# A change to a kernel

A Trainium2 kernel in Tile. Each change is traced through the code before it is run; then its result is given, and at the end why.

## The inputs

From the reference program:

~~~python
D_MODEL = 1024
BATCH = 1
SEQ = 256
DEPTH = 2
GRID_W = 64
CTX_LEN = 256
EPS = 1e-6
ROPE_BASE = 10000.0
ATTN_BLOCK = 128
A_HEADS = 4
A_DK = 128
A_DV = 128
A_WIDTH = A_HEADS * A_DK
HGRN_CHUNK = 16
B_HEADS = 4
B_HALF = 64
B_DV = 2 * B_HALF
B_WIDTH = B_HEADS * B_DV
EVEN_IN = 5 * A_WIDTH + 3 * B_WIDTH
C_HEADS = 16
C_KV_HEADS = 4
C_HEAD_DIM = 64
C_WINDOW = 128
ODD_IN = (C_HEADS + 2 * C_KV_HEADS) * C_HEAD_DIM
N_EXPERTS = 16
N_GROUPS = 4
EXPERTS_PER_GROUP = N_EXPERTS // N_GROUPS
TOP_K = 2
D_EXPERT = 1024
MOE_BLOCK = 128
N_EVEN = (DEPTH + 1) // 2
N_ODD = DEPTH // 2
F32 = jnp.float32
DEPTH_2 = 1
F_GROUP_W = 128
F_WIDTH = D_MODEL // 2
F_GROUPS = F_WIDTH // F_GROUP_W
D_INNER = (3 * D_MODEL) // 2
SSD_HEAD_DIM = 64
SSD_HEADS = D_INNER // SSD_HEAD_DIM
SSD_GROUPS = 4
D_STATE = 128
CONV_W = 3
CHUNK = 128
CONV_CH = D_INNER + 2 * SSD_GROUPS * D_STATE
N_BRANCH = 2
P_IN = F_WIDTH + D_INNER + CONV_CH + 2 * SSD_HEADS + N_BRANCH * D_MODEL
EC_FACTOR = 2
def setup_inputs(seed=0):
    out = dict(first_inputs(seed))
    for name, value in second_inputs(seed + 1).items():
        if name != "x":
            out[name + "_2"] = value
    return out
def setup_inputs(seed=0):
    import zlib
    import numpy as np
    out = dict(_drawn_inputs(seed))
    spreads = {}
    factors = {'hgrn_lb_logits': 3.872,
     'hgrn_onorm_g': 3.215,
     'swa_sink': 8.0,
     'norm_ffn_post_2': 4.029,
     'd_skip_2': 2.953}
    for name, (base, spread) in spreads.items():
        noise = np.random.default_rng([zlib.crc32(name.encode()), seed]).standard_normal(out[name].shape)
        drawn = base * np.exp(spread * noise) if base else spread * noise
        out[name] = __import__('jax').numpy.asarray(drawn.astype(out[name].dtype))
    for name, factor in factors.items():
        out[name] = (out[name] * factor).astype(out[name].dtype)
    return out
~~~

## The kernel

This version passes the check below. Parts that the changes do not touch are left out, as marked.

~~~python
import math
from contextlib import ExitStack
import concourse.bass as bass
import concourse.tile as tile
from concourse import mybir
F = mybir.dt.float32
FR = mybir.dt.float32r
BF = mybir.dt.bfloat16
I32 = mybir.dt.int32
U8 = mybir.dt.uint8
AF = mybir.ActivationFunctionType
OP = mybir.AluOpType
AX = mybir.AxisListType
D = 1024
KT = 8
NEG = -1.0e30
class Pack:
    def __init__(self):
        self.off, self.n, self.parts = {}, 0, []
    def add(self, name, a):
        a = a.reshape(128, -1)
        self.off[name] = (self.n, a.shape[1])
        self.n += a.shape[1]
        self.parts.append(a)
    def array(self):
        import numpy as np
        return np.ascontiguousarray(np.concatenate(self.parts, axis=1).astype(np.float32, copy=False))
def pack_params(inp):
# ... lines 29 to 35 left out
    def onrows(v):
        v = np.asarray(v).reshape(-1, 1)
        return np.concatenate([v, np.zeros((128 - v.shape[0], 1), v.dtype)], axis=0)
    p = Pack()
    p.add("cT", np.stack([cols(inp["c"]), cols(inp["c_ctx"])], axis=2))
    p.add("c2T", np.stack([cols(inp["c_2"]), cols(inp["c_ctx_2"])], axis=2))
# ... lines 42 to 57 left out
    p.add("convw", cw.transpose(2, 0, 1))
    p.add("convb", cols(inp["conv_b_2"][0]))
    p.add("ssdn", cols(inp["ssd_norm_2"][0]))
    p.add("bgate", cols(inp["b_gate_2"][0].reshape(-1)))
    p.add("dskip", cols(np.repeat(np.asarray(inp["d_skip_2"][0]), 64)))
# ... lines 63 to 68 stand in the diff
    i = np.arange(128)
    p = Pack()
    p.add("id", np.eye(128))
    rot = np.zeros((128, 128))
    for m in range(128):
# ... lines 74 to 79 left out
    t = np.arange(256)
    inv = (f(1.0) / (f(10000.0) ** (np.arange(0, 32, 2, dtype=f) / f(32)))).astype(f)
    ar = ((t // 64).astype(f)[:, None] * inv).astype(f)
    ac = ((t % 64).astype(f)[:, None] * inv).astype(f)
    ang = np.concatenate([ar, ar, ac, ac], axis=-1).astype(np.float64).T
    p.add("cos", np.concatenate([np.cos(ang)] * 2, axis=0))
    p.add("sin", np.concatenate([np.sin(ang)] * 2, axis=0))
# ... lines 87 to 91 left out
    q = np.arange(256)
# ... lines 93 to 100 left out
    p.add("cs", np.concatenate([np.cos(w), np.sin(w)], axis=1))
# ... lines 102 to 105 left out
    p.add("e24", (i[:, None] % 32 == np.arange(24)[None, :]) & (i[:, None] < 96))
    p.add("stk", ((i[:, None] % 32) == np.arange(16)[None, :]))
    p.add("grp", i[:, None] == 32 * np.arange(4)[None, :])
    p.add("e16", np.broadcast_to(np.arange(16), (128, 16)))
    p.add("d4", np.broadcast_to(4 - np.arange(4), (128, 4)))
    lane = i[:, None] + 128 * np.arange(4)[None, :]
    p.add("lane", np.concatenate([lane, lane + 512], axis=1))
# ... lines 113 to 119 stand in the diff
    out = {}
    for part, names in CONST_PARTS.items():
        q = Pack()
        for n in names:
            o, w = p.off[n]
            i = list(p.off).index(n)
            q.add(n, p.parts[i])
        out[part] = q
    return out
CONST_PARTS = {
    "con": ["id", "e24", "trif", "trib", "stk", "grp", "e16", "d4", "lane", "slot32"],
# ... lines 131 to 135 left out
    "slots": ["slot256", "slotp"],
}
def level_masks():
    import numpy as np
    i = np.arange(128)
# ... lines 141 to 151 left out
class Weights:
    def __init__(self, tiles, per):
        self.tiles, self.per = tiles, per
    def __call__(self, k, i, j):
        return self.tiles[k // self.per][:, k % self.per, i:j]
class Ahead:
    def __init__(self, k, W, seq):
        self.k, self.W, self.seq, self.w, self.next = k, W, list(seq), {}, None
    def prepare(self):
        self.next = None
        if self.seq and self.seq[0]:
            c0, n, m = self.seq[0]
            if c0 not in self.w:
                self.w[c0] = self.k.wcols(self.W, c0, n)
            self.next = self.k.parts(self.w[c0], m)
# ... lines 167 to 175 left out
class K:
    def __init__(self, tc, A, poff, coff, probe, stop):
        self.tc, self.nc, self.A = tc, tc.nc, A
# ... lines 179 to 185 left out
    def C(self, name):
        if name == "ones":
            return self.ones
        for part, off in self.coff.items():
            if name in off:
                o, n = off[name]
                return self.cons[part][:, o:o + n]
# ... lines 193 to 196 left out
    def ps(self, n=512, name="ps"):
        t = self.psum.tile([128, 512], F, name="ps")
        return t[:, :n] if n != 512 else t
# ... lines 200 to 219 left out
    def end_phase(self, keep=False):
# ... lines 221 to 232 left out
    def u4(self, name="u4"):
        return self.big[1024].tile([128, 1024], F, tag="u4", name=name)
    def u3(self, name="u3"):
        return self.big[768].tile([128, 768], F, tag="u3", name=name)
    def u2(self, name="u2"):
        return self.big[512].tile([128, 512], F, tag="u2", name=name)
    def x4(self, name="x"):
        return self.xp.tile([128, 1024], F, tag="x", name=name)
    def sm(self, n, dt=F, name="sm"):
        w = 32 if n <= 32 else 64 if n <= 64 else 128
        return self.smalls[w].tile([128, n], dt, tag=f"s{w}", name=name)
    def keep(self, n, name, dt=F):
        return self.const.tile([128, n], dt, name=name)
# ... lines 246 to 249 left out
    def copy(self, out, in_, eng=None):
        if eng is None:
            self.flip ^= 1
            eng = "v" if self.flip else "s"
        if eng == "v":
            self.nc.vector.tensor_copy(out, in_)
        else:
            self.nc.scalar.activation(out, in_, AF.Copy)
    def ts(self, out, a, s1, s2=None, op0=OP.mult, op1=None):
        if s2 is None:
            self.nc.vector.tensor_scalar(out, a, s1, None, op0=op0)
        else:
            self.nc.vector.tensor_scalar(out, a, s1, s2, op0=op0, op1=op1 or OP.add)
    def tt(self, out, a, b, op):
        self.nc.vector.tensor_tensor(out, a, b, op=op)
    def mul(self, out, a, b):
        self.tt(out, a, b, OP.mult)
    def add(self, out, a, b):
        self.tt(out, a, b, OP.add)
    def stt(self, out, a, s, b, op0, op1):
        self.nc.vector.scalar_tensor_tensor(out, a, s, b, op0=op0, op1=op1)
# ... lines 271 to 277 left out
        tiles = []
# ... lines 279 to 284 left out
    def wrows(self, src, r0=0, n=1024, pairs=False):
        tiles = []
        for j in range(n // 256):
            t = self.wtile(2, 1024)
            part = src[r0 + 256 * j:r0 + 256 * j + 256]
            self.nc.sync.dma_start(t, part.rearrange("(p k) n -> p k n" if pairs else "(k p) n -> p k n", p=128))
            tiles.append(t)
        return Weights(tiles, 2)
    def chosen(self, e, *W):
        loads, (i,) = self.nc.values_load_multi_w_load_instructions(
            e, engines=[mybir.EngineType.SP], min_val=0, max_val=15,
            skip_runtime_bounds_check_because="the places of 16 experts are a permutation, made on the chip")
        for load in loads:
            self.tc.keep_in_program_order(load)
        return [w[bass.ds(i, 1)].rearrange("a d f -> (a d) f") for w in W]
# ... lines 300 to 308 left out
        self.nc.vector.tensor_scalar(i, x.bitcast(I32), 1, None, op0=OP.logical_shift_right)
# ... lines 310 to 332 left out
    def square(self, acc, views, j, nt, scale=None, eng=None):
# ... lines 334 to 344 left out
        for b in range(n // 128):
            self.nc.tensor.matmul(acc[32 * b:32 * b + 32, 0:128], self.C("ones")[:, 0:32],
                                  s[:, b * 128:(b + 1) * 128], start=(j == 0), stop=(j == nt - 1),
                                  tile_position=(0, 32 * b))
# ... lines 349 to 356 left out
    def rms_steps(self, cols, width, acc=None):
# ... lines 358 to 376 left out
        self.ts(t, t, 1.0, op0=OP.add)
# ... lines 378 to 381 left out
        for _ in self.gemv_steps(*a):
            pass
    def gemv_steps(self, src, cs, bias, modT, chunks):
        for n in chunks:
            w = self.wcols(src, n * 512)
            pg = self.ps(128)
            for kt in range(KT):
                for g in range(4):
                    self.nc.tensor.matmul(pg[32 * g:32 * g + 32, :], cs[:, kt, :],
                                          w(kt, g * 128, (g + 1) * 128),
                                          start=(kt == 0), stop=(kt == KT - 1),
                                          tile_position=(0, 32 * g))
# ... lines 394 to 402 left out
    def coef(self, modT, g, m, name):
# ... lines 404 to 413 left out
        for kt in range(KT):
# ... lines 415 to 470 left out
        self.nc.vector.tensor_reduce(ms, s, axis=AX.X, op=OP.add)
# ... lines 472 to 478 left out
    def normed(self, X, diag, a, c, out):
        for m in range(KT):
# ... lines 481 to 483 left out
            hi, lo, v = out(m)
# ... lines 485 to 498 left out
    def shift_rows(self, S, i, t=None):
# ... lines 500 to 503 left out
    def normmod(self, parts, A, S, rp=None):
# ... lines 505 to 507 left out
        per = 1024 // n
# ... lines 509 to 518 left out
    def first_norm(self, parts, cs, mod):
        acc = self.ps(128)
# ... lines 521 to 530 left out
        A = self.keep(16, "a0").rearrange("p (k i) -> p k i", i=2)
        h = [[], []]
        for half in range(2):
# ... lines 534 to 539 left out
            for j in (4 * half, 4 * half + 2):
# ... lines 541 to 548 left out
                hi, lo = (self.u4(n).rearrange("p (k n) -> p k n", k=2) for n in ("hh", "hl"))
# ... lines 550 to 590 left out
    def even(self, hT, fill):
        W = self.A["even_w_in"][0]
# ... lines 593 to 596 left out
        first = {"fwd": 512, "bwd": 1024, "q": 0, "v": 1536, "aq": 2560, "ak": 3072, "av": 3584, "g": 2048}
        order = [(n, h) for h in range(4) for n in ("fwd", "bwd", "q")] + \
# ... lines 599 to 604 left out
        def unit(name, m):
            if (name, m) not in ready:
                prepare(name, m)
            hi, lo = ready.pop((name, m))
# ... lines 609 to 688 left out
        on = self.keep(1, "on_half")
# ... lines 690 to 709 left out
    def both(self, y):
# ... lines 711 to 713 left out
    def hgrn(self, h, FH, q, v, Y, on, have_v):
        nc = self.nc
        qc = 0.5 / math.sqrt(128.0)
        if True:
# ... lines 718 to 773 left out
            order = [(0, (2, 3, 0)), (1, (3, 2, 1))]
# ... lines 775 to 783 left out
            S = {}
# ... lines 785 to 818 left out
        acc = self.ps(128)
# ... lines 820 to 838 left out
        nc.vector.tensor_reduce(ls, pr, axis=AX.X, op=OP.add)
# ... lines 840 to 845 left out
    def diff_block(self, h, b, aq, ak, av, po, nlam):
# ... lines 847 to 850 left out
        mx, sm = self.sm(2), self.sm(2)
# ... lines 852 to 873 left out
        at = self.u2("at")
# ... lines 875 to 915 left out
        self.nc.vector.tensor_reduce(m, v, axis=AX.X, op=OP.max)
# ... lines 917 to 920 left out
        self.nc.vector.tensor_reduce(m2, eq, axis=AX.X, op=OP.max)
        self.tt(eq, eq, m2.unsqueeze(2).to_broadcast([128, nb, n]), OP.is_equal)
        return eq
    def total(self, a, b, nb, out):
        t = self.sm(nb * 16).rearrange("p (b n) -> p b n", n=16)
        self.mul(t, a, b)
        self.nc.vector.tensor_reduce(out, t, axis=AX.X, op=OP.add)
    def counts(self, M, nb, l):
# ... lines 929 to 937 left out
        base = self.keep(16, f"cnt{l}")
# ... lines 939 to 942 left out
    def route_steps(self, p, nb, l, after_counts=None):
# ... lines 944 to 948 left out
        self.ts(aff, aff, 1.0, op0=OP.add)
# ... lines 950 to 958 left out
        for d in range(1, 4):
            at = lambda o: cmp[:, :, o:o + 5 * (4 - d) - 4:5]
# ... lines 961 to 969 left out
        nc.vector.tensor_reduce(m1, top, axis=AX.X, op=OP.add)
# ... lines 971 to 979 left out
        pre, cnt = self.counts(M, nb, l)
        if after_counts:
            after_counts(oh1, oh2)
        self.oh = (oh1, oh2)
        out = self.keep(6 * nb, f"rt{l}").rearrange("p (j b) -> p j b", j=6)
        for k, oh in enumerate((oh1, oh2)):
            self.total(oh, pre, nb, out[:, 2 + k])
        def rest(more=()):
            for k, oh in enumerate((oh1, oh2)):
                for row, o in more or ((self.C("e16"), out),):
                    self.total(oh, row.unsqueeze(1).to_broadcast([128, nb, 16]), nb, o[:, k])
                self.total(oh, aff, nb, out[:, 4 + k])
            ws = self.sm(nb)
            self.add(ws, out[:, 4], out[:, 5])
            nc.vector.reciprocal(ws, ws)
            self.tt(out[:, 4:6], out[:, 4:6], ws.unsqueeze(1).to_broadcast([128, 2, nb]), OP.mult)
        return out, cnt, rest
    def ranked(self, cnt):
        nc = self.nc
        key, rank, place, base, cap, t = (self.sm(16) for _ in range(6))
        e16 = self.C("e16")
        self.stt(key, cnt, 16.0, e16, OP.mult, OP.add)
        self.ts(key[:, 0:1], key[:, 0:1], 65536.0, op0=OP.add)
        rows = lambda v: v.unsqueeze(1).to_broadcast([128, 16, 16])
        cols = lambda v: v.unsqueeze(2).to_broadcast([128, 16, 16])
        sel, w = (self.u2("place")[:, :256].rearrange("p (i e) -> p i e", i=16) for _ in range(2))
        self.tt(w, rows(key), cols(key), OP.is_gt)
        nc.vector.tensor_reduce(rank, w, axis=AX.X, op=OP.add)
        self.ts(t, rank, 8.5, op0=OP.is_gt)
        self.ts(cap, rank, 0.0, op0=OP.is_equal)
        self.stt(place, t, -15.0, cap, OP.mult, OP.add)
        self.stt(place, rank, 2.0, place, OP.mult, OP.add)
        self.tt(base, t, cap, OP.subtract)
        self.ts(base, base, 32.0, -64.0, OP.mult, OP.add)
        self.stt(base, place, 96.0, base, OP.mult, OP.add)
        self.ts(place, place, -1.0, op0=OP.add)
        self.ts(cap, t, -64.0, 128.0, OP.mult, OP.add)
        self.tt(sel, rows(place), cols(e16), OP.is_equal)
        self.mul(w, sel, rows(e16))
        expert = self.sm(16, I32, name="order")
        self.reduce_int(expert, w)
        return base, cap, sel, w, expert
    def reduce_int(self, out, v):
        t = self.sm(16)
        self.nc.vector.tensor_reduce(t, v, axis=AX.X, op=OP.add)
        self.copy(out, t, "v")
    def moe0(self, X, htok, srow, kr, lg, modT):
        nc, A = self.nc, self.A
        self.load_const("iota", self.u2("ciota"))
        h2d = self.dram.tile([640, 1024], F, name="h2d")
        def tokens():
            for b, t in enumerate(htok):
                for j in range(2):
                    c = slice(512 * j, 512 * j + 512)
# ... lines 1034 to 1041 left out
        def lanes(*oh):
            for k in range(2):
                self.ts(tok[:, k, :, 0], oh[k], self.C("lane")[:, 0:1])
                self.mul(tok[:, k, :, 1], oh[k], self.C("e16")[:, 0:4].unsqueeze(2).to_broadcast([128, 4, 16]))
        res = {}
        def routing():
            res["rt"] = yield from self.route_steps(lg, 4, 0, lanes)
        self.weave(routing(), tokens())
        rt, cnt, rest = res["rt"]
        e, r, wt = rt[:, 0:2], rt[:, 2:4], rt[:, 4:6]
# ... lines 1052 to 1054 left out
        for k in range(2):
            for b in range(4):
                self.ts(hits[:, k, b], iota, r[:, k, b:b + 1], op0=OP.is_equal)
                self.mm(pt, hits[:, k, b], tok[:, k, b].rearrange("p j n -> p (j n)"), k == 0 and b == 0,
                        k == 1 and b == 3)
        idx = self.keep(16, "idx", I32)
        ti, tj, idx0 = self.sm(16), self.sm(16), self.sm(1, I32)
# ... lines 1062 to 1070 stand in the diff
            nc.gpsimd.indirect_dma_start(
                out=xg[0:n], out_offset=None, in_=h2d[0:512],
                in_offset=bass.IndirectOffsetOnAxis(ap=at, axis=0))
            return xg
        xg = [gather(0)]
        base, cap, sel, tmp, order = self.ranked(cnt)
        self.mul(tmp, sel, tj.unsqueeze(1).to_broadcast([128, 16, 16]))
        self.reduce_int(idx, tmp)
        xg.append(gather(1))
        pos, capt = (self.keep(8, n).rearrange("p (k b) -> p k b", k=2) for n in ("pos0", "ov0"))
        excess = self.sm(16)
        self.tt(excess, cnt, cap, OP.subtract)
        self.ts(excess, excess, 0.0, op0=OP.max)
        excess = self.excess(0, excess)
        rest(((base, pos), (cap, capt)))
        over = self.sm(8).rearrange("p (k b) -> p k b", k=2)
        self.tt(over, r, capt, OP.subtract)
        ov = capt
        self.ts(ov, over, -0.5, op0=OP.is_gt)
        self.add(pos, pos, r)
        W = A["moe_w_gate"][0], A["moe_w_up"][0], A["moe_w_down"][0]
        Wg, Wu, Wd = [u[0] for u in W]
        w = self.wrows(Wg, pairs=True)
        ready = [self.wparts(w, kt) for kt in range(READY)]
        def add(b, f, t):
            if b % 2 == 0:
                self.shift_rows(modT[:, 40:48, :], b // 2, t)
            self.mul(f, f, t)
            self.add(X[b], X[b], f)
        def all_tokens():
            for k, oh in enumerate(self.oh):
                self.total(oh, self.C("e16").unsqueeze(1).to_broadcast([128, 4, 16]), 4, e[:, k])
            self.copy(r, over, "v")
            return h2d
        self.overflow(0, 512, 0, rt, excess, ov, all_tokens, add)
        last = slots(15).start
        self.stt(pos, ov, 4096.0, pos, OP.mult, OP.add)
        posi = self.keep(8, "posi", I32).rearrange("p (k b) -> p k b", k=2)
        self.ts(posi, pos, float(last), op0=OP.min)
        self.ts(pos, pos, float(-last), op0=OP.add)
        yd = self.dram.tile([last + 1, 1024], F, name="yd")
        z = self.u4("z")
        nc.vector.memset(z[0:1], 0.0)
        nc.gpsimd.dma_start(yd[last:last + 1], z[0:1])
        xT = self.t8(xg[0])
        s, pg = {}, self.product(xT, w, ready=ready)
        def product(x, a, w, inside={}):
            if not few(x):
                return self.product(a, w, inside)
            p = self.ps()
            for kt in range(KT):
                if kt in inside:
                    inside[kt]()
                for g in range(2):
                    nc.tensor.matmul(p[64 * g:64 * g + 64], a(kt), w(kt, 512 * g, 512 * g + 512), start=kt == 0,
                                     stop=kt == KT - 1, tile_position=(0, 64 * g))
# ... lines 1127 to 1143 left out
        def silu(x, pg):
            s[x] = self.u4("sg")
            for half, p in enumerate(pg):
                self.act(s[x][:, half * 512:(half + 1) * 512], p, AF.Silu)
# ... lines 1148 to 1164 left out
        ys, held = {}, []
# ... lines 1166 to 1172 left out
        def weights():
# ... lines 1174 to 1183 left out
        py, nxt = None, {}
        for x in range(16):
# ... lines 1186 to 1197 left out
            if x < 15:
                xT = nxt["x"]
                down = Wd
                Wg, Wu, Wd = self.chosen(order[0:1, x + 1:x + 2], *W)
# ... lines 1202 to 1207 left out
            py = product(x, nxt["h"], w, {15: {2: collect}}.get(x, {}))
# ... lines 1209 to 1233 left out
    def excess(self, l, cnt):
        mi, ci = self.keep(1, f"mi{l}", I32), self.keep(16, f"ci{l}", I32)
        self.nc.vector.tensor_reduce(mi, cnt, axis=AX.X, op=OP.max)
        self.copy(ci, cnt, "v")
        return ci, mi
    def overflow(self, l, T, C, rt, cnt, ov, store_h, add):
        nc, tc, A = self.nc, self.tc, self.A
# ... lines 1241 to 1244 left out
        with tc.If(most > C):
# ... lines 1246 to 1273 left out
            for k in range(2):
                for b in range(nb):
                    at = bass.IndirectOffsetOnAxis(ap=ti[:, k, b:b + 1], axis=0)
                    nc.gpsimd.indirect_dma_start(out=otok, out_offset=at, in_=tki[:, b:b + 1], in_offset=None)
                    at = bass.IndirectOffsetOnAxis(ap=ti[:, k, b:b + 1], axis=0)
                    nc.gpsimd.indirect_dma_start(out=ow, out_offset=at, in_=rt[:, 4 + k, b:b + 1], in_offset=None)
            Wg, Wu, Wd = A["moe_w_gate"][l], A["moe_w_up"][l], A["moe_w_down"][l]
            ix, wx = self.keep(1, f"ix{l}", I32), self.keep(1, f"wx{l}")
            xg, hT = self.u4("xgo"), self.u4("hTo").rearrange("p (k n) -> p k n", k=8)
            xT = self.u4("xTo").rearrange("p (k n) -> p k n", k=8)
            wb = [self.u4("wo") for _ in range(2)]
            pb = [self.ps() for _ in range(4)]
            with tc.For_i(0, 16) as e:
                ne = nc.values_load(ci[0:1, bass.ds(e, 1)], min_val=0, max_val=T)
                for r in range(NB):
                    with tc.If(ne > C + 128 * r):
                        s0 = e * (NB * 128) + r * 128
# ... lines 1291 to 1324 left out
    def halves(self, views, name):
        n = views[0].shape[-1]
        per, new = (3, self.u3) if len(views) == 12 else (1024 // n, self.u4)
        hs, ls = [], []
        for j in range(0, len(views), per):
            hi, lo = new(name + "h"), new(name + "l")
# ... lines 1331 to 1336 left out
    def parts(self, w, m):
        hi, lo = (self.u4(t).rearrange("p (k n) -> p k n", k=8) for t in ("hi", "lo"))
# ... lines 1339 to 1341 left out
    def proj3s(self, hl, h, n):
        hi, lo = hl
        p = self.ps(n)
        for kt in range(KT):
# ... lines 1346 to 1348 left out
    def rows_product(self, src, nk, x):
        acc = [self.ps() for _ in range(4)]
        for k in range(nk):
# ... lines 1352 to 1354 left out
            hi, lo = self.u4("hi"), self.u4("lo")
# ... lines 1356 to 1364 left out
    def rows_product_tok(self, src, nk, x):
        acc = [[self.ps(), self.ps()] for _ in range(2)]
        for k in range(nk):
# ... lines 1368 to 1370 left out
            hi, lo = self.u4("hi"), self.u4("lo")
# ... lines 1372 to 1392 left out
    def t8(self, x):
        hi, lo = (self.u4(n).rearrange("p (k n) -> p k n", k=8) for n in ("xh", "xl"))
# ... lines 1395 to 1401 left out
    def wparts(self, w, kt):
        hi, lo = self.u4("hi"), self.u4("lo")
        self.split(w(kt, 0, 1024), hi, lo)
        return hi, lo
    def product(self, x, w, inside={}, ready=()):
        p = [self.ps() for _ in range(2)]
        for kt in range(KT):
            hi, lo = ready[kt] if kt < len(ready) else self.wparts(w, kt)
# ... lines 1410 to 1416 left out
    def odd(self, hp, start, context, fill):
        nc, A = self.nc, self.A
        W = A["odd_w_qkv"][0]
# ... lines 1420 to 1483 left out
        def attend(b):
# ... lines 1485 to 1487 left out
            for j in range(8):
# ... lines 1489 to 1492 left out
                s = [self.ps() for _ in R]
# ... lines 1494 to 1497 left out
                Pm, sm = [], [self.sm(2) for _ in R]
                for i, t in enumerate(s):
                    h = 2 * j + i
                    mx = self.sm(1)
                    nc.vector.tensor_reduce(mx, t, axis=AX.X, op=OP.max)
# ... lines 1503 to 1514 left out
                at = []
                for i in range(2):
# ... lines 1517 to 1519 left out
                    at.append(self.u2("at"))
                    self.copy(at[i], pt, "s")
                yield None
                for n in range(4):
                    for i, r in enumerate(R):
                        nc.tensor.matmul(po[j][0][r, c], v[n][:, g * 64:g * 64 + 64], at[i][:, n * 128:(n + 1) * 128],
                                         start=(n == 0), stop=(n == 3), tile_position=(0, 64 * i))
# ... lines 1527 to 1532 left out
        def slowly():
            for i, _ in enumerate(fill):
                yield None
                for _ in range(PACE[i % 2]):
# ... lines 1537 to 1539 left out
    def combine(self, acc, ys, owT, G, first):
        S, n = 128 // G, 1024 // G
        for b in range(2):
            for y in ys:
                for dg in range(G):
                    r = slice(dg * S, dg * S + S)
# ... lines 1546 to 1567 stand in the diff
                else:
                    self.ts(t[:, j % 4], p[:, j % 2], a, c, OP.mult, OP.add)
                xT[g].append(t[:, j % 4])
        def group(g):
            if parts:
                return group4(g)
            oh = onehot(g)
            xT[g] = self.u4("xTs").rearrange("p (k n) -> p k n", k=8)
            for j in range(2):
                p = self.ps()
                for k in range(4):
                    kt = 4 * j + k
                    for b in range(2):
                        self.mm(p[:, k * 128:(k + 1) * 128], self.pair_block(htok[b], kt),
                                oh[:, b * 128:(b + 1) * 128], b == 0, b == 1)
                for k in range(4):
                    kt = 4 * j + k
                    v, a, c = p[:, k * 128:(k + 1) * 128], coef[:, 0, kt:kt + 1], coef[:, 1, kt:kt + 1]
                    if k % 2:
                        self.act(xT[g][:, kt, :], v, AF.Identity, scale=a, bias=c)
# ... lines 1588 to 1629 stand in the diff
            if x < 15:
# ... lines 1631 to 1649 stand in the diff
            for h in range(2):
                nc.tensor.matmul(acc[b][h], self.C("id"), X[b][:, 512 * h:512 * h + 512], start=True, stop=False,
                                 skip_group_check=True)
        XH, XL = [[self.x4(n) for _ in range(2)] for n in ("xh", "xl")]
        for b in range(2):
            for h, (u, v) in enumerate(zip(self.pieces(XH[b], 2), self.pieces(XL[b], 2))):
                self.act(u.bitcast(FR), acc[b][h], AF.Copy, scale=kr[:, b:b + 1])
                self.stt(v.bitcast(FR), acc[b][h], kr[:, b:b + 1], u, OP.mult, OP.subtract)
        row = self.u4("row").rearrange("p (j n) -> p j n", j=2)
        for j, v in enumerate((pos, wt)):
            p = self.ps()
            for k in range(2):
                for b in range(2):
# ... lines 1663 to 1678 stand in the diff
                r = row[:, :, 256 * k:256 * k + 256]
                self.stt(t[:, k], r[:, 0], c, r[:, 1], OP.is_equal, OP.mult)
            if x % 2 == 0:
                self.owT = self.u2("owT").rearrange("p (k n) -> p k n", k=2)
            o = self.owT[:, x % 2]
            nc.vector.scalar_tensor_tensor(t[:, 0], t[:, 0], 0.0, t[:, 1], op0=OP.add, op1=OP.add, accum_out=ws)
            self.ts(o.bitcast(FR), t[:, 0], 0.0, op0=OP.not_equal)
# ... lines 1686 to 1696 stand in the diff
        def more(x):
            if x == FILL[0]:
                self.ring2_end()
                self.fill_big = {**base, **{w: own.enter_context(self.tc.tile_pool(name=f"fill{w}", bufs=n, side="right"))
                                            for w, n in ((1024, FILL[2]), (768, FILL[3]))}}
            if x >= FILL[0]:
                self.big = self.fill_big
                for _ in range(FILL[1] if x < 16 else 1000):
                    next(fill, None)
                self.big = base
        gate = self.u2("gate")
        for j in range(2):
            p = self.ps()
# ... lines 1710 to 1717 stand in the diff
            for b in range(2):
                h = self.u4("hrow")
                self.add(h, XH[b], XL[b])
                self.mul(h, h, arow)
                self.add(h, h, srow)
                nc.gpsimd.dma_start(h2d[b * 128:(b + 1) * 128, :], h)
            return h2d
        def add(b, f, t):
            if b == 0:
                self.shift_rows(modT[:, 40:48, :], 0, t)
            self.mul(f, f, t)
# ... lines 1729 to 1735 stand in the diff
        self.cw = self.keep(60, "cwh").rearrange("p (k c) -> p k c", k=3)
        self.ts(self.cw, self.P("convw").rearrange("p (k c) -> p k c", k=3), 0.5)
        self.cb = self.keep(20, "cbh")
        self.ts(self.cb, self.P("convb"), 0.5)
        self.bgh = self.keep(16, "bgh")
# ... lines 1741 to 1754 left out
    def conv_slice(self, U, hT, n, ch0, rows, name):
        t = (self.u3 if n == 3 else self.u4)(name).rearrange("p (m n) -> p m n", m=n)
        for m in range(n):
            p = U.take(hT, 256)
# ... lines 1759 to 1769 left out
    def dt_part(self, hT, tag):
# ... lines 1771 to 1773 left out
        for kt in range(KT):
            self.mm(p[0:48], w(kt, 0, 48), hT[kt], kt == 0, kt == KT - 1)
# ... lines 1776 to 1781 left out
        self.tt(z, z, v, OP.min)
        self.act(e, z, AF.Exp)
        yield None
        self.ts(z, e, 2.0, op0=OP.add)
# ... lines 1786 to 1796 left out
        self.ts(v, v, 0.0, op0=OP.max)
# ... lines 1798 to 1840 left out
        X = []
# ... lines 1842 to 1870 left out
    def mixer2(self, hT, hp, X, coef):
        nc, A = self.nc, self.A
        W = A["w_in_2"][0]
# ... lines 1874 to 1970 left out
        parts = {}
        def normed(k):
            g, j = k // 3, k % 3
            if j == 0:
                hi, lo = parts[g] = [self.u3(n).rearrange("p (m n) -> p m n", m=3) for n in ("yh", "yl")]
# ... lines 1976 to 1986 left out
        ps = drive(prod)
# ... lines 1988 to 2020 left out
    def scan_group(self, g, got):
# ... lines 2022 to 2033 left out
        first = [True] * 4
# ... lines 2035 to 2092 left out
    def post(self, X, mix, corow, scale=1.0):
# ... lines 2094 to 2096 left out
        X = [self.pieces(x, n) for x in X]
# ... lines 2098 to 2106 left out
    def moe2(self, X, kr, p, coef, fill):
        nc, A = self.nc, self.A
        n3 = lambda t: t.rearrange("p (b n) -> p b n", n=16)
        mx = self.sm(2)
        nc.vector.tensor_reduce(mx, n3(p), axis=AX.X, op=OP.max)
# ... lines 2112 to 2115 left out
        nc.vector.tensor_reduce(s, aff, axis=AX.X, op=OP.add)
        nc.vector.reciprocal(s, s)
        self.mul(aff, aff, s.unsqueeze(2).to_broadcast([128, 2, 16]))
# ... lines 2119 to 2121 left out
        at, wk = self.u2("eat")[0:16, 0:256], self.u2("ewk")[0:16, 0:256]
        self.copy(at, pa[0:16], "v")
        self.copy(wk, pa[0:16], "v")
        for _ in range(4):
# ... lines 2126 to 2128 left out
        self.tt(wk, wk, at, OP.not_equal)
# ... lines 2130 to 2133 left out
        M = self.sm(32, BF, name="Mb").rearrange("p (b n) -> p b n", n=16)
# ... lines 2135 to 2137 left out
        pre, _ = self.counts(M, 2, 2)
        self.ts(pre, pre, 64.0, op0=OP.add)
# ... lines 2140 to 2142 left out
        slot = self.C("slot32")
        def onehot(j):
            t = self.u2("oh")
            for b in range(2):
                self.tt(t[:, b * 128:(b + 1) * 128].rearrange("p (e s) -> p e s", e=4),
                        slot.unsqueeze(1).to_broadcast([128, 4, 32]),
                        pre[:, b, 4 * j:4 * j + 4].unsqueeze(2).to_broadcast([128, 4, 32]), OP.is_equal)
                self.ts(t[:, b * 128:(b + 1) * 128], t[:, b * 128:(b + 1) * 128], kr[:, b:b + 1])
            return t
        def onehotw(x):
            t = self.u2("ow")
            for b in range(2):
                self.ts(t[:, b * 128:(b + 1) * 128].rearrange("p (e s) -> p e s", e=4),
                        slot.unsqueeze(1).to_broadcast([128, 4, 32]),
                        pre[:, b, x:x + 1], sel[:, b, x:x + 1], OP.is_equal, OP.mult)
            return t
        def weights(x):
# ... lines 2160 to 2163 left out
            t = self.u2("owT")
            self.copy(t[:, :256], p)
            return t
        def gated(p, owT):
            y = self.u2("ys")
            self.copy(y[:, :256], p)
# ... lines 2170 to 2177 stand in the diff
        pool = lambda n, b, **k: stack.enter_context(tc.tile_pool(name=n, bufs=b, **k))
        self.const = pool("const", 1)
        self.smalls = {w: pool(f"small{w}", b) for w, b in ((32, 24), (64, 10), (128, 4))}
        self.ring = pool("ring", RING)
# ... lines 2182 to 2187 left out
        parts = self.load_x()
# ... lines 2189 to 2201 left out
        hT = self.first_norm(parts, cs, mod0)
        def fill(got):
# ... lines 2204 to 2206 left out
        YT = self.even(hT, fill)
        ws = [self.wcols(A["even_w_out"][0], c) for c in (0, 512)]
        X = self.load_tokens()
        a1, s1 = self.coef(mod0, self.P("nffn0"), 4, "a1"), mod0[:, 24:32, :]
# ... lines 2211 to 2213 left out
        htok = [self.u4("htok") for _ in range(4)]
# ... lines 2215 to 2219 left out
        def done(h, b, v):
            self.stat_add(st, h, b, v)
            nc.gpsimd.tensor_tensor(htok[b][:, 512 * h:512 * h + 512], v, arow[b // 2, h], op=OP.mult)
        self.out_proj(ws, YT, X, mod0, rows, done)
        kr, lg = self.logits(st)
        self.phase(*PHASES["moe0"], keep=True)
        finish = self.moe0(X, htok, srow, kr, lg, mod0)
# ... lines 2227 to 2234 left out
        nc, A = self.nc, self.A
# ... lines 2236 to 2254 left out
    def run1(self, X, finish=None):
        tc, nc, A = self.tc, self.nc, self.A
# ... lines 2257 to 2283 left out
        coef = self.paired(a3, s3)
        st = self.stat(1, self.router_w(A["router_w"]), a3, s3)
        X = X[0:2]
# ... lines 2287 to 2291 left out
        acc, close = self.moe1(X, kr, lg, a3, s3, coef, mod1, self.ctx2_steps(mod2))
# ... lines 2293 to 2300 left out
        X = [self.x4("xt") for _ in range(2)]
# ... lines 2302 to 2307 left out
        nc.vector.tensor_reduce(t, self.token_squares(xp), axis=AX.X, op=OP.add)
# ... lines 2309 to 2320 left out
        at = lambda m: [x[m // 4][:, m % 4] for x in t]
        drive(self.normed(X, diag, a5[:, :, 0], mod2[:, 0:8, 0], at))
        hh, hl, hT = zip(*[at(m) for m in range(KT)])
# ... lines 2324 to 2331 left out
    def run2(self, X, mod2, hT, hp):
        tc, nc, A = self.tc, self.nc, self.A
# ... lines 2334 to 2345 left out
        row = []
        def fill(x):
            if x == 2:
                row.append(self.shift_rows(co[:, 1].unsqueeze(2), 0, self.x4("crow")))
        acc = self.moe2(X, kr, lg, coef6, fill)
# ... lines 2351 to 2356 left out
        X = [self.x4("x") for _ in range(4)]
# ... lines 2358 to 2360 left out
    def load_x(self):
        parts = []
# ... lines 2363 to 2393 left out
def body(tc, A, poff, coff, probe=None, stop=None):
# ... lines 2395 to 2398 left out
def kernel(**inputs):
# ... lines 2400 to 2405 left out
    A, feed = {}, {}
    for name, a in arrays.items():
        feed[f"in_{name}_dram"] = a
        A[name] = nc.dram_tensor(f"in_{name}_dram", a.shape, _mybir.dt.from_np(a.dtype), kind="ExternalInput").ap()
    A["out"] = nc.dram_tensor("out_0_dram", (256, 1024), F, kind="ExternalOutput").ap()
# ... lines 2411 to 2415 left out
~~~

## The check

Each version is built for the chip and then run in the instruction-level simulator with its race detector on. The run must end, and the outputs must be finite and agree with the reference within bounds. A version can fail by a data race, a semaphore race, a deadlock, NaN or inf, wrong values, a read of memory that it has not written, or a refusal by the build. The simulator fills memory that was never written with NaN and refuses most reads of bytes that still belong to an earlier tile. Tile gives a tile its slot at its first write; tiles of one tag take their slots in the order in which the code first writes them, while other ready work may be reordered; a deadlock over slots is found when the kernel is built. The race detector takes semaphore waits and drains, with what follows from them, as order. Queue order serves between TensorE's matmuls and transposes, except in the row-tile case below; on another engine it does not order a compute instruction's write after an earlier compute instruction's read, whatever the distance. It also counts as data races, when nothing orders them, two engines on one PSUM bank and 32-partition quadrant, reads included; two matmuls from different row tiles of one tiling mode into one bank and quadrant; and two Pool instructions in which different Q7 cores both read or both write the same 16 partitions, the cores being counted from each operand's start partition. A wait on an engine's compute instruction covers its earlier compute instructions. Most reads of SBUF or PSUM bytes last written under another tensor's name are refused, padding included.

## Change 1, to the kernel above

~~~diff
--- before.py
+++ after.py
@@ -63,6 +63,9 @@
     p.add("dtb", onrows(inp["dt_bias_2"][0]))
     p.add("alog", onrows(inp["a_log_2"][0]))
     return p
+START = [0] + [96 * x + (32 if x % 2 else 64) for x in range(1, 16)]
+def few(x):
+    return x % 2 == 0 and x > 0
 def pack_consts():
     import numpy as np
     f = np.float32
@@ -113,7 +116,7 @@
     p.add("iota", np.broadcast_to(np.arange(128), (128, 128)))
     p.add("slot32", np.broadcast_to(np.arange(32), (128, 32)))
     p.add("slot256", np.broadcast_to(np.arange(256), (128, 256)))
-    p.add("slotp", i[:, None] % 64 + 64 * np.arange(16)[None, :])
+    p.add("slotp", np.stack([START[x] // 2 + i % (32 if few(x) else 64) for x in range(16)], axis=1))
     return p
 def const_parts():
     p = pack_consts()
@@ -1062,9 +1065,7 @@
         self.copy(ti, pt[:, 0:16], "v")
         self.stt(idx0, pt[:, 16:17], 128.0, ti[:, 0:1], OP.mult, OP.add)
         self.stt(tj, pt[:, 16:32], 128.0, ti, OP.mult, OP.add)
-        few = lambda x: x % 2 == 0 and x > 0
-        start = [0] + [96 * x + (32 if x % 2 else 64) for x in range(1, 16)]
-        slots = lambda x: slice(start[x], start[x] + (64 if few(x) else 128))
+        slots = lambda x: slice(START[x], START[x] + (64 if few(x) else 128))
         def gather(x):
             xg, n = self.u4("xg"), 64 if few(x) else 128
             at = (idx[:, x:x + 1] if x else idx0)[0:n]
@@ -1546,22 +1547,19 @@
                     self.nc.tensor.matmul(acc[b][dg], owT[r, b * 128:(b + 1) * 128], y[r, :n],
                                           start=(first and (b == 0 or G == 2)), stop=False, skip_group_check=True,
                                           tile_position=(dg * S, 0))
-    def experts(self, htok, coef, onehot, weights, G, Wg, Wu, Wd, fill, gated, acc, parts=None):
-        S, n = 128 // G, 1024 // G
-        nj = n // 128
-        per = 256 // S if parts else G
+    def experts(self, htok, coef, onehot, weights, G, at, W, fill, gated, acc, parts=None):
         xT, s = {}, {}
         def group4(g):
-            oh = onehot(g)
+            oh, n = onehot(g)
             xT[g] = []
             for j in range(KT):
                 if j % 4 == 0:
-                    t = self.u4("xTs").rearrange("p (k n) -> p k n", k=4)
+                    t = self.u4("xTs").rearrange("p (k n) -> p k n", k=4)[:, :, :n]
                 if j % 2 == 0:
-                    p = self.ps().rearrange("p (k n) -> p k n", k=2)
+                    p = self.ps().rearrange("p (k n) -> p k n", k=2)[:, :, :n]
                 for i, (b, m) in enumerate((b, m) for b in range(2) for m in range(2)):
                     self.mm(p[:, j % 2], self.pair_block(parts[m][b], j).bitcast(FR),
-                            oh[:, b * 256:(b + 1) * 256].bitcast(FR), i == 0, i == 3)
+                            oh[:, b * 256:b * 256 + n].bitcast(FR), i == 0, i == 3)
                 a, c = coef[:, 0, j:j + 1], coef[:, 1, j:j + 1]
                 if j % 2:
                     self.act(t[:, j % 4], p[:, j % 2], AF.Identity, scale=a, bias=c)
@@ -1588,42 +1586,50 @@
                     else:
                         self.ts(xT[g][:, kt, :], v, a, c, OP.mult, OP.add)
         def first(x, w):
-            if x % per == 0 and x // per not in xT:
-                group(x // per)
-            p, s0 = self.ps(n), x % per * S
+            q, s0 = at(x)
+            if q not in xT:
+                group(q)
+            g = G(x)
+            S, n = 128 // g, 1024 // g
+            p = self.ps(n)
             for kt in range(KT):
-                a = xT[x // per][kt] if parts else xT[x // per][:, kt]
-                for g in range(G):
-                    self.nc.tensor.matmul(p[g * S:(g + 1) * S, :], a[:, s0:s0 + S],
-                                          w(kt, g * n, (g + 1) * n),
-                                          start=(kt == 0), stop=(kt == KT - 1), tile_position=(0, g * S))
+                a = xT[q][kt] if parts else xT[q][:, kt]
+                for i in range(g):
+                    self.nc.tensor.matmul(p[i * S:(i + 1) * S, :], a[:, s0:s0 + S], w(kt, i * n, (i + 1) * n),
+                                          start=(kt == 0), stop=(kt == KT - 1), tile_position=(0, i * S))
             return p
         def silu(x, p):
-            s[x] = self.u2("sgs")[:, :n]
+            s[x] = self.u2("sgs")[:, :1024 // G(x)]
             self.act(s[x], p, AF.Silu)
-        def down(hT, w):
+        def down(x, hT, w):
+            g = G(x)
+            S, n = 128 // g, 1024 // g
+            nj = n // 128
             py = self.ps(n)
             for ft in range(8):
-                g, j = ft // nj, ft % nj
-                for dg in range(G):
-                    self.nc.tensor.matmul(py[dg * S:(dg + 1) * S, :],
-                                          hT[:, j * 128 + g * S:j * 128 + (g + 1) * S],
+                i, j = ft // nj, ft % nj
+                for dg in range(g):
+                    self.nc.tensor.matmul(py[dg * S:(dg + 1) * S, :], hT[:, j * 128 + i * S:j * 128 + (i + 1) * S],
                                           w(ft, dg * n, (dg + 1) * n),
                                           start=(ft == 0), stop=(ft == 7), tile_position=(0, dg * S))
             return py
-        silu(0, first(0, self.wrows(Wg[0], pairs=True)))
+        Wg, Wu, Wd = W(0)
+        silu(0, first(0, self.wrows(Wg, pairs=True)))
         last = None
         for x in range(16):
+            n = 1024 // G(x)
             if last:
                 y = gated(*last)
-            p = first(x, self.wrows(Wu[x], pairs=True))
+            p = first(x, self.wrows(Wu, pairs=True))
             self.mul(s[x], s[x], p)
             if last:
-                self.combine(acc, y, last[1], G, x == 1 and not parts)
+                self.combine(acc[G(x - 1)], y, last[1], G(x - 1), x == 1 and not parts)
+            wd = Wd
             if x < 15:
-                p = first(x + 1, self.wrows(Wg[x + 1], pairs=True))
+                Wg, Wu, Wd = W(x + 1)
+                p = first(x + 1, self.wrows(Wg, pairs=True))
             pt = self.ps(n)
-            for j in range(nj):
+            for j in range(n // 128):
                 self.tr(pt[:, j * 128:(j + 1) * 128], self.pair_block(s[x], j))
             hT = self.u2("hTs")
             self.copy(hT[:, :n], pt)
@@ -1631,19 +1637,28 @@
                 silu(x + 1, p)
             owT = weights(x)
             fill(x)
-            last = down(hT, self.wrows(Wd[x], pairs=True)), owT
-        self.combine(acc, gated(*last), last[1], G, False)
+            last = down(x, hT, self.wrows(wd, pairs=True)), owT
+        self.combine(acc[G(15)], gated(*last), last[1], G(15), False)
         fill(16)
     def moe1(self, X, kr, lg, gain, shift, coef, modT, fill):
         nc, A = self.nc, self.A
         rt, cnt, rest = self.route(lg, 2, 1)
-        rest()
-        e, r, wt = rt[:, 0:2], rt[:, 2:4], rt[:, 4:6]
-        ov = self.keep(4, "ov1").rearrange("p (k b) -> p k b", k=2)
-        self.ts(ov, r, 63.5, op0=OP.is_gt)
-        pos = self.keep(4, "pos1").rearrange("p (k b) -> p k b", k=2)
-        self.stt(pos, e, 64.0, r, OP.mult, OP.add)
+        r, wt = rt[:, 2:4], rt[:, 4:6]
+        pos, ov = (self.keep(4, n).rearrange("p (k b) -> p k b", k=2) for n in ("pos1", "ov1"))
+        base, cap, _, _, first = self.ranked(cnt)
+        self.ts(base, base, 0.5)
+        self.ts(cap, cap, 0.5)
+        rest(((base, pos), (cap, ov)))
+        self.add(pos, pos, r)
+        self.tt(r, r, ov, OP.subtract)
+        self.ts(ov, r, -0.5, op0=OP.is_gt)
         self.stt(pos, ov, -4096.0, pos, OP.mult, OP.add)
+        excess = self.sm(16)
+        self.tt(excess, cnt, cap, OP.subtract)
+        self.ts(excess, excess, 0.0, op0=OP.max)
+        excess = self.excess(1, excess)
+        order = cnt.bitcast(I32)
+        self.copy(order, first, "v")
         bank = [self.ps() for _ in range(4)]
         acc = [bank[0:2], bank[2:4]]
         for b in range(2):
@@ -1663,16 +1678,22 @@
                     c = 256 * k + 128 * b
                     self.tr(p[:, c:c + 128], v[:, k, b:b + 1].to_broadcast([128, 128]))
             self.copy(row[:, j], p)
+        for k, oh in enumerate(self.oh):
+            self.total(oh, self.C("e16").unsqueeze(1).to_broadcast([128, 2, 16]), 2, rt[:, k])
         slot, slotp = self.C("slot256"), self.C("slotp")
+        heads = (0, 5, 10, 15)
+        group = lambda x: sum(x >= h for h in heads) - 1
         def onehot(j):
+            x0 = heads[j]
+            n = 64 if x0 == 15 else 256
             t = self.u2("oh")
             at = self.sm(4).rearrange("p (k b) -> p k b", k=2)
-            self.ts(at, pos, float(-256 * j), op0=OP.add)
+            self.ts(at, pos, float(-START[x0] // 2), op0=OP.add)
             for b in range(2):
-                o = t[:, b * 256:(b + 1) * 256]
-                self.ts(o.bitcast(FR), slot, at[:, 0, b:b + 1], op0=OP.is_equal)
-                self.stt(o.bitcast(FR), slot, at[:, 1, b:b + 1], o, OP.is_equal, OP.add)
-            return t
+                o = t[:, b * 256:b * 256 + n]
+                self.ts(o.bitcast(FR), slot[:, :n], at[:, 0, b:b + 1], op0=OP.is_equal)
+                self.stt(o.bitcast(FR), slot[:, :n], at[:, 1, b:b + 1], o, OP.is_equal, OP.add)
+            return t, n
         def weights(x):
             c, t, ws = slotp[:, x:x + 1], self.u2("owk").rearrange("p (k n) -> p k n", k=2), self.sm(1)
             for k in range(2):
@@ -1686,11 +1707,19 @@
             self.wslot[x] = ws
             return o.bitcast(FR)
         self.wslot, done = {}, []
+        G = lambda x: 4 if few(x) else 2
         def gated(p, owT):
-            t = self.u2("ys")
-            self.stt(t, p, self.wslot[len(done)], gate, OP.mult, OP.mult)
+            x = len(done)
             done.append(1)
-            hi, lo = self.u2("ysh"), self.u2("ysl")
+            n = 1024 // G(x)
+            t, hi, lo = (self.u2(v)[:, :n] for v in ("ys", "ysh", "ysl"))
+            if few(x):
+                for q in range(4):
+                    o = slice(32 * q, 32 * q + 32)
+                    self.stt(t[o], p[o], self.wslot[x][o], gate[o, 256 * (q % 2):256 * (q % 2) + 256], OP.mult,
+                             OP.mult)
+            else:
+                self.stt(t, p, self.wslot[x], gate, OP.mult, OP.mult)
             self.split(t, hi, lo)
             return hi.bitcast(FR), lo.bitcast(FR)
         base, own = self.big, ExitStack()
@@ -1710,8 +1739,11 @@
             for k in range(4):
                 self.tr(p[:, k * 128:(k + 1) * 128], modT[:, 40 + 4 * j + k, 0:1].to_broadcast([128, 128]))
             self.copy(gate[64 * j:64 * j + 64], p[64 * j:64 * j + 64])
-        self.experts(None, coef, onehot, weights, 2, A["moe_w_gate"][1], A["moe_w_up"][1],
-                     A["moe_w_down"][1], more, gated, acc, (XH, XL))
+        both = A["moe_w_gate"][1], A["moe_w_up"][1], A["moe_w_down"][1]
+        self.experts(None, coef, onehot, weights, G, lambda x: (group(x), (START[x] - START[heads[group(x)]]) // 2),
+                     lambda x: self.chosen(order[0:1, x:x + 1], *both) if x else [w[0] for w in both], more, gated,
+                     {2: acc, 4: [[a[g // 2][:, 256 * (g % 2):256 * (g % 2) + 256] for g in range(4)] for a in acc]},
+                     (XH, XL))
         def store_h():
             h2d = self.dram.tile([384, 1024], F, name="h2d1")
             arow, srow = self.shift_rows(gain, 0), self.shift_rows(shift, 0)
@@ -1729,7 +1761,7 @@
             for h in range(2):
                 self.add(acc[b][h], acc[b][h], f[:, 512 * h:512 * h + 512])
         self.big = self.fill_big
-        self.overflow(1, 256, 64, rt, self.excess(1, cnt), ov, store_h, add)
+        self.overflow(1, 256, 0, rt, excess, ov, store_h, add)
         self.big = base
         return acc, own.close
     def ssd_params(self):
@@ -2170,8 +2202,9 @@
             return [y]
         bank = [self.ps() for _ in range(4)]
         acc = [[p[:, b * 256:(b + 1) * 256] for p in bank] for b in range(2)]
-        self.experts(X, coef, onehot, weights, 4, A["w_e_gate_2"][0], A["w_e_up_2"][0], A["w_e_down_2"][0],
-                     fill, gated, acc)
+        W = [A[n][0] for n in ("w_e_gate_2", "w_e_up_2", "w_e_down_2")]
+        self.experts(X, coef, onehot, weights, lambda x: 4, lambda x: (x // 4, 32 * (x % 4)),
+                     lambda x: [w[x] for w in W], fill, gated, {4: acc})
         return acc
     def run(self, stack):
         tc, nc, A = self.tc, self.nc, self.A
~~~

### Trace

1. The hunks, in order.
- H1: `START` and `few` move to module level. START = 0, 128, 256, 320, 448, 512, … 1472.
- H2: `slotp` column x becomes `START[x] // 2 + i % (32 or 64)`; shape stays [128,16].
- H3: `moe0` uses the global `START`, with the same values.
- H4: `experts` takes callables `G`, `at`, `W`; `group4` cuts its `u4` and `ps` views to n columns.
- H5: `first`, `silu`, `down` and the loop get a per-expert g; `combine` gets `acc[G(x - 1)]`.
- H6: `moe1` calls `ranked`, halves `base` and `cap`, forms `excess`, writes `order` into `cnt`.
- H7: `rt[:, k]` is written later; `heads`, `group` and `onehot` change.
- H8: `gated` gets a four-quadrant form that reads `gate`.
- H9: the call passes `chosen` weights and a four-way view of the banks in `acc`.
- H10: `overflow` gets C = 0. H11: `moe2` adapts its call.

2. Slot arithmetic (H1, H2, H6). Halved starts: 0, 64, 128, 160, 224, 256, 320, 352, 416, 448, 512, 544, 608, 640, 704, 736, ending at 800. In `ranked`, expert 0 gets `+65536`, so rank 0: t = 0, place' = 1, base = -32 - 64 + 96 = 0, place 0. This matches `[w[0] for w in both]`. Rank 1: place' = 2, base 128, place 1. Rank 8: base 1472, place 15. Rank 9: place' = 3, base 32 - 64 + 288 = 256, place 2, cap 64. Halved, base and cap agree with `slotp`: 32 slots at even places above 0, 64 elsewhere.

3. Groups (H7, H9). Heads 0, 5, 10, 15 start at 0, 256, 512, 736. Group 0 ends at 224 + 32 = 256; group 1 at 448 + 64 = 512. Group 2 needs 512 to 736 and gathers 256 columns; the last 32 duplicate place 15 and are never read, since x = 14 reads offset 192 to 224. Group 3 has n = 64, and x = 15 reads 0:64. `-START[x0] // 2` is exact for even starts. In `group4` the matmul, the evacuation and the reads all use the cut views, so no unwritten column is read.

4. Routing values (H6, H7, H10). `rest(((base, pos), (cap, ov)))` fills `pos` and `ov`; `pos` adds `r` before `r` is reduced by the cap. A token that fits has r - cap ≤ -1, so ov = 0. `overflow` then gets the reduced r, `excess` and C = 0, and expert ids from `rt[:, k]`, which the new `total` writes. `self.oh` is read late and `first` is an `sm(16)` tile copied after few allocations; the s32 pool has 24 slots. `order` is a view of `cnt`, a `keep` tile under one name, written after its readers `ranked` and `excess`; Tile tracks that write-after-read. Does the body of `overflow` need anything else? Lines 1241 to 1324 are mostly left out.

5. `first`, `down`, transposes (H5). For g = 4: S = 32, n = 256, outputs on partitions 0, 32, 64, 96 at `tile_position=(0, i * S)`. These are column tiles on separate quadrants, each with its own `start`, and all in one row tile. `down` indexes ft as i = ft // 2, j = ft % 2, reading `hT` columns below 256, which the copy wrote. `wd = Wd` is saved before `W(x + 1)` rebinds it, so x uses its own down weights.

6. `gated` for a few-expert (H8). `gate[64 * j:64 * j + 64]` holds channels 512j to 512j + 512. Quadrant q needs channels 256q onward: partitions 32q lie in half q // 2, columns 256(q % 2). That is what the line reads. `p[o]` is the only PSUM input, and `gate[o]` and `wslot[x][o]` start in the same quadrant. All four quadrants of `t` are written before `split`. This place is sound.

7. `combine` for G = 4 in `moe1` (H9). The line is `matmul(acc[b][dg], owT[r, ...], y[r, :n], ... tile_position=(dg * S, 0))` with dg innermost. The view is `a[g // 2][:, 256 * (g % 2):...]`, with `a = bank[0:2]` for b = 0. First use is at x = 3, combining x = 2:
- dg = 0: row tile 0, `bank[0]` columns 0:256
- dg = 1: row tile 32, `bank[0]` columns 256:512
- dg = 2: row tile 64, `bank[1]` columns 0:256
- dg = 3: row tile 96, `bank[1]` columns 256:512
For b = 1 the same pairs fall on `bank[2]` and `bank[3]`. The stationary operand has 128 columns, so each output covers all 128 partitions, hence all four quadrants. The pattern repeats for x = 4 through 14.

8. Does anything order dg = 0 and dg = 1? Both are 32-row tiles of one tiling mode, consecutive on TensorE, with no other engine between them. The check takes queue order between TensorE's matmuls except across row tiles of one tiling mode, and it counts two matmuls from different row tiles of one tiling mode into one bank and quadrant, when nothing orders them, as a race. The Trainium skill, page "PSUM — Partial Sum Buffer", says different row tiles cannot access one bank at the same time and software must synchronise them; disjoint columns do not help, since the unit is bank × quadrant. Tile gives two TensorE instructions queue order only. `skip_group_check=True` adds no wait. The earlier uses avoided this: G = 2 maps dg to `acc[b][0]` and `acc[b][1]`, separate banks, and `moe2` maps dg to four separate banks. The new view puts two row tiles in each bank: a data race, on the main path, independent of the routing data.

9. Would the build refuse earlier? In the G = 4 `combine`, `owT` and `y` are `FR` views starting at partitions 0, 32, 64, 96, equal to the tile rows. The Trainium skill does not say that float32r is barred from 32-row tiles. The output is column tile 0 with 128 columns, at most 256 fp32 wide. `chosen` loads an int32 on SP from a slice of `order`, one load per expert. No pool grows: `keep` sizes are unchanged, and one `xTs` pair per group remains live as before. `ranked` takes two `u2` tiles briefly; the pool sizes in `PHASES` are left out.

10. Accumulation flags. `first` is `x == 1 and not parts`, False in `moe1`; the identity matmul with `start=True` has set the bits on all 512 columns of each bank, so values would add correctly.

11. `moe2` (H11). `at` gives (x // 4, 32(x % 4)), equal to the old `x // per`, `x % per * S` with per = 4. `group` without `parts` still takes `onehot(g)` as a tile. Behaviour is unchanged.

12. Weighing. Indices, shapes and values hold through steps 2 to 6 and 10. No printed line gives a build refusal. The fault of step 8 is certain on every schedule and is met at the first few-expert `combine` in `moe1`. The forecast is a data race on the `acc` banks.

Verdict before the run: it fails with a data race (chance of passing: 12 in 100).

### Result

The version failed with a data race.

~~~text
PsumBankConflict: PSUM bank conflict (core 0): PE WRITE(ps_11779) and the earlier PE WRITE(ps_11779) both use PSUM bank 6, partitions 0-31, and nothing orders them: the earlier instruction is PE instruction #5841 and engine PE is only synchronized with PE instructions through #5836. PSUM collision: two Tensor Engine matmuls from different row tiles (stationary operands at SBUF partitions 0 and 32, tiling mode 32x128) write the same PSUM bank quadrant (partitions 0-127 and 0-127) without ordering. The PE array runs different row tiles of one tiling mode concurrently; on trn2 this is NRT error 1004 (PSUM_COLLISION) at 4 or more fp32 columns per matmul and silently wrong sums at 1-2 columns.
Prior Instruction I-12304 :  PE Matmult wait:S[Activation_49]>=820 out=[dt.float32@ps_11779_set:[[512, 128], [1, 256]]] in=[dt.float32r@ysh_12270_set:[[512, 32], [1, 256]], dt.float32r@owT_12225_set:[[512, 32], [1, 128]]] start_tensor_calc=False stop_tensor_calc=False tile_size=(32, 128) tile_position=(0, 0) 
Current Instruction I-12305 :  PE Matmult out=[dt.float32@ps_11779_set+256:[[512, 128], [1, 256]]] in=[dt.float32r@ysh_12270_set+16384:[[512, 32], [1, 256]], dt.float32r@owT_12225_set+16384:[[512, 32], [1, 128]]] start_tensor_calc=False stop_tensor_calc=False tile_size=(32, 128) tile_position=(32, 0) 
~~~

## Trying a fix

Step 8 found this fault. PE I-12304 and I-12305 are dg = 0 and dg = 1 of one `combine`, rows 0 and 32, columns 0 and +256 of `ps_11779`, bank 6. The repair must avoid different row tiles sharing a bank.

~~~diff
--- before.py
+++ after.py
@@ -1549,4 +1549,5 @@
                                           tile_position=(dg * S, 0))
     def experts(self, htok, coef, onehot, weights, G, at, W, fill, gated, acc, parts=None):
+        tiles, acc = acc
         xT, s = {}, {}
         def group4(g):
@@ -1624,5 +1625,5 @@
             self.mul(s[x], s[x], p)
             if last:
-                self.combine(acc[G(x - 1)], y, last[1], G(x - 1), x == 1 and not parts)
+                self.combine(acc, y, last[1], tiles, x == 1 and not parts)
             wd = Wd
             if x < 15:
@@ -1639,5 +1640,5 @@
             fill(x)
             last = down(x, hT, self.wrows(wd, pairs=True)), owT
-        self.combine(acc[G(15)], gated(*last), last[1], G(15), False)
+        self.combine(acc, gated(*last), last[1], tiles, False)
         fill(16)
     def moe1(self, X, kr, lg, gain, shift, coef, modT, fill):
@@ -1712,11 +1713,10 @@
             x = len(done)
             done.append(1)
-            n = 1024 // G(x)
-            t, hi, lo = (self.u2(v)[:, :n] for v in ("ys", "ysh", "ysl"))
+            t, hi, lo = (self.u2(v) for v in ("ys", "ysh", "ysl"))
             if few(x):
+                nc.vector.memset(t, 0.0)
                 for q in range(4):
-                    o = slice(32 * q, 32 * q + 32)
-                    self.stt(t[o], p[o], self.wslot[x][o], gate[o, 256 * (q % 2):256 * (q % 2) + 256], OP.mult,
-                             OP.mult)
+                    o, c = slice(32 * q, 32 * q + 32), slice(256 * (q % 2), 256 * (q % 2) + 256)
+                    self.stt(t[o, c], p[o], self.wslot[x][o], gate[o, c], OP.mult, OP.mult)
             else:
                 self.stt(t, p, self.wslot[x], gate, OP.mult, OP.mult)
@@ -1743,5 +1743,5 @@
         self.experts(None, coef, onehot, weights, G, lambda x: (group(x), (START[x] - START[heads[group(x)]]) // 2),
                      lambda x: self.chosen(order[0:1, x:x + 1], *both) if x else [w[0] for w in both], more, gated,
-                     {2: acc, 4: [[a[g // 2][:, 256 * (g % 2):256 * (g % 2) + 256] for g in range(4)] for a in acc]},
+                     (2, acc),
                      (XH, XL))
         def store_h():
@@ -2205,5 +2205,5 @@
         W = [A[n][0] for n in ("w_e_gate_2", "w_e_up_2", "w_e_down_2")]
         self.experts(X, coef, onehot, weights, lambda x: 4, lambda x: (x // 4, 32 * (x % 4)),
-                     lambda x: [w[x] for w in W], fill, gated, {4: acc})
+                     lambda x: [w[x] for w in W], fill, gated, (4, acc))
         return acc
     def run(self, stack):
~~~

Each 64-row tile now carries two 32-row blocks on disjoint halves of 512 columns, zeros elsewhere, so a few-slot expert sums exactly into one bank per row tile, as 64-slot experts do. `owT` already repeats its slots every 32 rows. `u2` tiles and their order stay the same, and `moe2` keeps its four banks. The left-out `split`, pools and overflow body could still hide a second fault, but none shows in the printed lines. Chance of passing: 80 in 100.

The patched version passed the check.

The run confirms the 64-row layout with its zeroed halves, though not on a chip. The patch cures the fault: each row tile again has its own bank, and no wait was added. The try's sentence that the repair must avoid different row tiles sharing a bank was too strict: they may share one when their writes are ordered. It keeps the reduced slots and gives up the 32-row tiles of `combine` at the few-slot places, where half of each 64-row block of `t` is now zero, at the price of a `memset`. The printed lines show no other place to mend.

## Why change 1 failed

Two matmuls from different row tiles of one tiling mode must not write one PSUM bank and quadrant unordered, even at disjoint columns. The message and the Trainium skill, page "PSUM — Partial Sum Buffer", agree on this. Before the change, `moe1` gave each of its two row tiles its own bank. A chip would be harmed: at this width the page reports error 1004.

The trace in hindsight. Steps 7 and 8 decided it, with the right cause. The numbers of steps 2 and 3 recount correctly.

Step 7 says the pattern repeats "for x = 4 through 14"; only the even places do, seven with place 2. Step 9 says "one load per expert"; there are 15, since place 0 takes `w[0]`.

Step 9's doubt is settled for the builder: float32r in a 32x128 tile was built, and space sufficed. Step 4 rested on the left-out body of `overflow`, step 9 on the unseen `PHASES`. The patched version keeps the same `overflow` call and passes; whether its branch ran is not shown. No second fault showed.

To carry over. When a change gives matmuls more row tiles, map each row tile to the PSUM bank and quadrants of its output. Two row tiles of one tiling mode in one bank and quadrant collide unless ordered, even at disjoint columns.
